# A change to a kernel

A Trainium2 kernel in raw Bass. Each change is traced through the code before it is run; then its result is given, and at the end why.

## The inputs

From the reference program:

~~~python
D_MODEL = 1024
BATCH = 1
SEQ = 1024
DEPTH = 1
HEAD_DIM = 64
D_MIX = D_MODEL
D_ATTN = D_MIX // 2
D_SGU = D_MIX - D_ATTN
N_ATTN_HEADS = D_ATTN // HEAD_DIM
N_SGU_GROUPS = D_SGU // HEAD_DIM
SGU_GROUP_DIM = D_SGU // N_SGU_GROUPS
D_IN_PROJ = 3 * D_ATTN + 2 * D_SGU
DILATED_BRANCHES = ((128, 1), (512, 4), (2048, 16))
SGU_CHUNK = 128
D_FF = 4 * D_MODEL
N_REL_BUCKETS = 32
REL_MAX_DISTANCE = 1024
RMS_EPS = 1e-6
LN_EPS = 1e-5
NEG_INF = -1e30
N_HEADS = 8
N_KV_HEADS = 2
ATTN_WIDTH = N_HEADS * HEAD_DIM
CONV_CH = D_MODEL - ATTN_WIDTH
N_IDX_HEADS = 8
IDX_DIM = 64
TOPK_MAX = 256
CONV_K = 31
D_FF_2 = 4 * D_MODEL
ROPE_THETA = 500000.0
Q_BLOCK = 128
EPS = 1e-6
SPLITS = (ATTN_WIDTH, N_KV_HEADS * HEAD_DIM, N_KV_HEADS * HEAD_DIM,
          N_IDX_HEADS * IDX_DIM, IDX_DIM, N_IDX_HEADS, 2 * CONV_CH)
D_IN = ATTN_WIDTH + 4 * N_KV_HEADS * HEAD_DIM // 2 + N_IDX_HEADS * IDX_DIM + IDX_DIM + N_IDX_HEADS + 2 * CONV_CH
_drawn_inputs = setup_inputs
def setup_inputs(seed=0):
    out = dict(first_inputs(seed))
    for name, value in second_inputs(seed + 1).items():
        if name != "x":
            out[name + "_2"] = value
    return out
def setup_inputs(seed=0):
    import zlib
    import numpy as np
    out = dict(_drawn_inputs(seed))
    spreads = {}
    factors = {'sgu_ln_b': 5.699,
     'b_ada_2': 6.038,
     'g_mix_2': 8.0,
     'conv_b_2': 56.694,
     'conv_norm_g_2': 44.689,
     'conv_norm_b_2': 64.0,
     'g_mlp_2': 8.0,
     'g_final_2': 8.408}
    for name, (base, spread) in spreads.items():
        noise = np.random.default_rng([zlib.crc32(name.encode()), seed]).standard_normal(out[name].shape)
        drawn = base * np.exp(spread * noise) if base else spread * noise
        out[name] = __import__('jax').numpy.asarray(drawn.astype(out[name].dtype))
    for name, factor in factors.items():
        out[name] = (out[name] * factor).astype(out[name].dtype)
    return out
~~~

## The kernel

This version passes the check below. Parts that the changes do not touch are left out, as marked.

~~~python
from contextlib import ExitStack
import numpy as np
import concourse.bass as bass
from concourse import mybir
F32 = mybir.dt.float32
F32R = mybir.dt.float32r
U32 = mybir.dt.uint32
U8 = mybir.dt.uint8
I32 = mybir.dt.int32
ACT = mybir.ActivationFunctionType
ALU = mybir.AluOpType
AX = mybir.AxisListType
P = 128
S = 1024
D = 1024
KT_N = D // P
HALF = 512
NT = S // P
DH = 64
HEADS = 8
ATT = HEADS * DH
D_FF = 4 * D
GROUPS = D_FF // D
TOPK = 256
TOPK_TILE = TOPK // P
CONV_K = 31
PAD = CONV_K - 1
SGU_G = 8
FAR = -1e30
HIGHEST = 3.4028234e38
# ... lines 31 to 59 left out
A_XT = A_WLO + 8192
A_XH = A_XT + 32768
A_XL = A_XH + 32768
A_R = A_XL + 32768
N_STRIP = 512
N_TABLE = 2 * S + 2 * N_STRIP
N_SCORE = sum(P * (i + 1) for i in range(TOPK_TILE, NT))
def score_at(i):
    return sum(P * (j + 1) for j in range(TOPK_TILE, i))
# ... lines 69 to 90 left out
    def __init__(self, sem, n=0):
        self.sem, self.n = sem, n
# ... lines 93 to 95 left out
    def wait(self, eng, by=0):
        self.n += by
        if self.n > 0:
            eng.wait_ge(self.sem, self.n)
def build(nc, slabs, ada, xT, vecs, lnrow, sgu_wT, rel_bias, positions, consts, hot, outT, dbg=None):
    ctx = ExitStack()
    def at(name, shape, off, dt=F32):
        return nc.alloc_sbuf_tensor_at(name, shape, dt, offset=off)
    def sem(name):
        return ctx.enter_context(nc.semaphore(name))
    vec = at("vec", [P, N_VEC], A_VEC)
    cst = at("cst", [P, N_CONST], A_CONST)
    ident, swap, ones, flip = (cst[:, n * P:(n + 1) * P] for n in range(4))
    freq = cst[:, 4 * P:4 * P + 1]
    small_at = [A_SMALL]
    def small(name, n, dt=F32):
        t = at(name, [P, n], small_at[0], dt)
        small_at[0] += -(-4 * n // 32) * 32
        assert small_at[0] <= A_RAW
        return t
# ... lines 116 to 118 left out
    XT = at("XT", [P, KT_N, S], A_XT)
    XH = at("XH", [P, KT_N, S], A_XH, F32R)
    XL = at("XL", [P, KT_N, S], A_XL, F32R)
# ... lines 122 to 147 left out
    QA = [at(f"QA{b}", [P, S], A_XH + 8192 + 4096 * b) for b in range(2)]
    QR = [at("QR0", [P, S], A_XH, F32R), at("QR1", [P, S], A_R, F32R)]
    KR = [at("KR0", [P, S], A_XH + 4096, F32R), at("KR1", [P, S], A_R + 16384, F32R)]
    PT = [at(f"PT{b}", [P, HALF], A_XL + 2048 * b) for b in range(4)]
# ... lines 152 to 160 stand in the diff
    USQ = at("USQ", [P, S], A_R + 65536 + 4096)
    RBS = at("RBS", [P, S], A_R + 65536 + 4096)
    ADA = [at(f"ADA{b}", [P, KT_N, P], A_R + 65536 + 8192 + 4096 * b) for b in range(2)]
    RED = [at(f"RED{b}", [P, P], A_R + 65536 + 16384 + 512 * b) for b in range(2)]
# ... lines 165 to 171 stand in the diff
    MASK01 = at("MASK01", [P, 3 * P], o); o += 4 * 3 * P
    A_COS = o
    COS = at("COS", [P, S], o); o += 4096
    SIN = at("SIN", [P, S], o); o += 4096
# ... lines 176 to 196 stand in the diff
    tab_spill = nc.dram_tensor("tab_spill", [HEADS * N_TABLE], F32, kind="Internal").ap()
    tiled = lambda t: t.rearrange("(k p) t -> p k t", p=P)
    xT_v, spill_v, out_v = tiled(xT), tiled(x_spill), tiled(outT)
    RB = small("RB", 8)
    var = small("var", NT)
    root = small("root", NT)
# ... lines 203 to 212 stand in the diff
    scl = small("scl", 16)
    silc = small("silc", 8)
    wi = small("wi", NT * 8)
    NQ = NT - TOPK_TILE
    sgn = small("sgn", NQ)
    need = small("need", NQ)
    most = small("most", NQ)
    cnt = small("cnt", NQ)
    keep = small("keep", NQ, U32)
    mag = small("mag", NQ, U32)
    cand = small("cand", NQ, U32)
    thr = small("thr", NQ)
# ... lines 225 to 233 left out
    x_hi, x_split = sem("x_hi"), sem("x_split")
    turned_in, turned, turn_out = sem("turned_in"), sem("turned"), sem("turn_out")
# ... lines 236 to 242 stand in the diff
    zeros_set = sem("zeros_set")
    values_ready = sem("values_ready")
    guard_scores, guard_taken = sem("guard_scores"), sem("guard_taken")
    row_ready, row_made = sem("row_ready"), sem("row_made")
# ... lines 247 to 254 stand in the diff
    xre_loaded = [sem(f"xre_loaded{b}") for b in range(4)]
    xt_ready = sem("xt_ready")
# ... lines 257 to 262 left out
    swapped, roped = sem("swapped"), sem("roped")
    raw_copied = sem("raw_copied")
    ki_doubled, wi_turned, wi_ready = sem("ki_doubled"), sem("wi_turned"), sem("wi_ready")
    idx_scores, idx_relu, idx_added, idx_masked = sem("idx_scores"), sem("idx_relu"), sem("idx_added"), sem("idx_masked")
    v2_turned, v2_ready = sem("v2_turned"), sem("v2_ready")
    cu_raw, sig_ready, glu_ready = sem("cu_raw"), sem("sig_ready"), sem("glu_ready")
    conv_ready, conv_mean, conv_centred = sem("conv_ready"), sem("conv_mean"), sem("conv_centred")
    cand_ready, act_counted = sem("cand_ready"), sem("act_counted")
    cleared, out_stored, mask01 = sem("cleared"), sem("out_stored"), sem("mask01")
    def V(name, k=0):
        c = VCOL[name] + k
# ... lines 274 to 285 stand in the diff
    def halves(h):
        a, b = slice(0, DH), slice(DH, P)
        return (b, a) if h % 2 else (a, b)
    GUARD_AHEAD = 12
    GUARD_EARLY = 10
    PV_BEHIND = 3
# ... lines 292 to 295 left out
    def far_keys(back, tile):
        c, a = divmod(tile, 2)
        first = S - 1 - c - 4 * (P * a + P - 1)
# ... lines 299 to 316 left out
    def slabs_of(eng, g0, first, last, body):
        pairs = (last - first) // 2
# ... lines 319 to 346 left out
    def _(pool):
# ... lines 348 to 441 left out
        for b in range(2):
            pool.wait_ge(ada_loaded[b], 16 * 24)
            pool.tensor_tensor(ADA[b][:, :, :], ADA[b][:, :, :],
                               silc[:, :].unsqueeze(2).broadcast_to([P, KT_N, P]), ALU.mult).then_inc(ada_prod, 1)
# ... lines 446 to 450 left out
        pool.wait_ge(x_split, 32)
        pool.wait_ge(spilled, 32)
        pool.dma_start(POSI[:, :], positions.broadcast_to([P, S])).then_inc(pos_loaded, 16)
        pool.memset(CU[:, :, 0:PAD], 0.0).then_inc(pool_seq, 1); pseq.n += 1
        pool.memset(MASK01[:, :], 0.0).then_inc(pool_seq, 1); pseq.n += 1
        pseq.wait(pool)
        for c in (0, 2):
            pool.affine_select(out=MASK01[:, c * P:(c + 1) * P], in_=MASK01[:, c * P:(c + 1) * P], compare_op=ALU.is_ge,
                               fill=-FAR, base=0, pattern=[[-1, P]], channel_multiplier=1).then_inc(mask01, 1)
        pool.wait_ge(roped, 1)
        pool.dma_start(KI[DH:P, :], KI[0:DH, :]).then_inc(ki_doubled, 16)
        for n, i in enumerate(range(TOPK_TILE, NT)):
            pool.wait_ge(idx_added, HEADS * (n + 1))
# ... lines 464 to 470 stand in the diff
            pool.dma_start(out_v[:, k, :], XT[:, k, :]).then_inc(out_stored, 16)
        pool.wait_ge(out_stored, 16 * KT_N)
    @block.scalar
    def _(act):
        aseq = Tally(act_seq)
# ... lines 476 to 478 left out
        def hi(g, b, h):
# ... lines 480 to 482 left out
            act.activation(whi[b][:, :, :].rearrange("p k n -> p (k n)"), raw[b][:, :], ACT.Copy).then_inc(hi_ready, 1)
        def hi_next(g, b, h):
            hi(g + 1, 1 - b, h + (1 if b else 0))
        def square(k, src, wait, sq=SQ):
            act.wait_ge(*wait)
# ... lines 488 to 496 left out
        def splits(n, dst, bias=None, func=ACT.Identity, scale=None):
            for k in range(n):
                t_hf.wait(act, 1)
                act.activation(XH[:, dst + k, :], HF[k % 2][:, :], ACT.Identity,
                               bias=bias(k) if bias else 0.0).then_inc(x_hi, 1)
# ... lines 502 to 570 left out
        def inverse(h):
            own, other = halves(h)
# ... lines 573 to 577 left out
        def dilated_attention():
# ... lines 579 to 583 left out
            for n in range(NT * HEADS):
# ... lines 585 to 588 left out
                act.activation(PT[n % 4][:, :], PT[n % 4][:, :], ACT.Exp).then_inc(pt_ready, 1)
# ... lines 590 to 599 left out
            sums_copy(HEADS - 1)
            inverse(HEADS - 1)
        def attended(k):
# ... lines 603 to 631 stand in the diff
                act.activation(XH[:, k0 + k, :], TPf[(base + k) % 2], ACT.Copy).then_inc(x_hi, 1)
        act.wait_ge(slab_done, 1 + OUT1)
        round_pair(0)
        turned_hi(4, 4, 16)
        dilated_attention()
        for k in range(2, 4):
            act.wait_ge(st_ready, NT * HEADS)
# ... lines 639 to 691 left out
        def step(m, func=ACT.Copy, scale=1.0, dst=None, waits=()):
# ... lines 693 to 703 left out
        for i in range(TOPK_TILE, NT):
            for h in range(HEADS):
                act.wait_ge(idx_scores, n + 1)
                if n >= 2:
                    act.wait_ge(idx_added, n - 1)
                act.activation(T2[n % 2][:, 0:P * (i + 1)], Gf[n % 2][:, 0:P * (i + 1)], ACT.Relu,
                               scale=DH ** -0.5).then_inc(idx_relu, 1)
                n += 1
        act.wait_ge(idx_added, HEADS * NQ)
        t_bit, t_counted = Tally(cand_ready), Tally(act_counted)
        def count_signs(bits):
            for _ in range(bits):
                t_bit.wait(act, 1)
                for n in ACT_TILES:
                    w = P * (TOPK_TILE + n + 1)
                    if t_counted.n >= 2:
                        act.wait_ge(act_counted, t_counted.n - 1)
                    t_counted.inc(act.activation((TK1, TK2)[t_counted.n % 2][:, 0:w],
# ... lines 722 to 727 stand in the diff
            else:
                j, gate = divmod(m - S_CONV, 2)
                if gate:
                    step(m, dst=SIG[:, :], func=ACT.Sigmoid, waits=[(glu_ready, j)] if j else [])
# ... lines 732 to 748 stand in the diff
            t_sqi.inc(act.activation(SQ2[j % 2][:, :], YC[:, j, :], ACT.Square))
        norm_root()
        for j in range(4):
            t_hf.wait(act, 1)
            if j >= 2:
                act.wait_ge(x_split, 36 + j - 1)
            act.activation(HC[j % 2][:, :], YC[:, j, :], ACT.Silu, scale=V("conv_g", j),
                           bias=V("conv_nb", j)).then_inc(act_seq, 1)
            aseq.n += 1
            aseq.wait(act)
            act.activation(XH[:, 4 + j, :], HC[j % 2][:, :], ACT.Copy).then_inc(x_hi, 1)
# ... lines 760 to 765 left out
    def _(pe):
# ... lines 767 to 795 left out
        def norm(tiles=KT_N, ssq=SSQ, dg=DG):
# ... lines 797 to 851 left out
        def turn_mixed(src, n, base, xbase, between=None):
            for k in range(n):
                if between:
                    between(k)
                if k >= 2:
                    pe.wait_ge(x_split, xbase + k - 1)
                for t in range(NT):
                    last = pe.transpose(TP[(base + k) % 2][:, t // 4, (t % 4) * P:(t % 4 + 1) * P], src(k, t), ident)
                last.then_inc(turned, 1)
# ... lines 861 to 1006 left out
        for i in range(TOPK_TILE, NT):
            for h in range(HEADS):
                at_p = slice((h % 2) * DH, (h % 2 + 1) * DH)
                if n >= 2:
                    pe.wait_ge(idx_relu, n - 1)
                for c in range(0, i + 1, 4):
                    cw = min(4, i + 1 - c) * P
                    last = pe.matmul(G[n % 2][:, c // 4, 0:cw], QI[at_p, h // 2, i * P:(i + 1) * P],
                                     KI[at_p, c * P:c * P + cw], start=True, stop=True)
                last.then_inc(idx_scores, 1)
                n += 1
        pe.wait_ge(idx_relu, n)
        for m in range(5, 19):
            g = IN2 + m
            product(g, g % 2, g // 2, XH, XL)
            if 6 <= m <= 10:
                swap_pairs(m - 1)
            if m == 11:
                pe.wait_ge(psum_free[(g - 1) % 2], (g - 1) // 2 + 2)
# ... lines 1026 to 1089 stand in the diff
                                 start=(j == 0), stop=(j == 3))
        last.then_inc(conv_mean, 1)
        norm(4, SSQ2, DG2)
        product(OUT2, OUT2 % 2, OUT2 // 2, XH, XL, x_split, 32)
# ... lines 1094 to 1098 left out
    def _(dve):
# ... lines 1100 to 1104 left out
        def seq(ins):
            d.inc(ins)
            d.wait(dve)
# ... lines 1108 to 1128 left out
        def norm(width, eps, tiles=KT_N, sq=SQ, ssq=SSQ, dg=DG, first=0):
# ... lines 1130 to 1156 left out
        def residual(src, gain, n0, behind=None):
# ... lines 1158 to 1167 left out
        for b, made in enumerate((Gf[0], Gf[1], TPf[0])):
# ... lines 1169 to 1206 left out
        def turned_values(j):
            for which in (1, 0):
                dve.wait_ge(turned, 8 + 2 * j + 2 - which)
                dve.tensor_copy(VV[:, which * NT:(which + 1) * NT, j * P:(j + 1) * P], TPf[1 - which].rearrange("p (t c) -> p t c", t=NT)).then_inc(turn_out, 1)
        for m in range(20):
# ... lines 1212 to 1219 left out
            if m == 12:
                sgu_affine(1, ALU.add)
            if 13 <= m < 17:
                gate(2 * m - 26)
                gate(2 * m - 25)
            if m >= 18:
# ... lines 1226 to 1254 stand in the diff
                    between(k)
                dve.wait_ge(turned, base + k + 1)
                dve.wait_ge(x_hi, xbase + k + 1)
                dve.tensor_tensor(XL[:, k0 + k, :], TPf[(base + k) % 2], XH[:, k0 + k, :].bitcast(F32),
                                  ALU.subtract).then_inc(x_split, 1)
        def guard(p):
# ... lines 1261 to 1268 left out
            dve.tensor_tensor_reduce(out=JUNK1[:, :], in0=flat(guard_out(p)), in1=BIAS[h % 2][:, 896 - i * P:896 - i * P + S], scale=1.0,
                                     scalar=HIGHEST, op0=ALU.add, op1=ALU.min,
                                     accum_out=nega[:, col:col + 1]).then_inc(guard_taken, 1)
# ... lines 1272 to 1305 left out
        norm(D, RMS_EPS, first=7)
# ... lines 1307 to 1368 left out
        norm(D, RMS_EPS, KT_N, SQF, SSQF, DGF, first=7)
# ... lines 1370 to 1417 left out
        tiles = [(n, i, SC[:, score_at(i):score_at(i + 1)]) for n, i in enumerate(range(TOPK_TILE, NT))]
        t_bit, t_counted = Tally(cand_ready), Tally(act_counted)
        def count(which, op, level):
            for r, n in enumerate(which):
                if r >= 2:
                    dve.wait_ge(dve_seq, d.n - 1)
                _, i, sc = tiles[n]
                d.inc(dve.tensor_scalar(JUNK[:, r % 2, 0:P * (i + 1)], sc, level(n), None, op, ALU.add,
                                        accum_out=cnt[:, n:n + 1]))
# ... lines 1427 to 1445 left out
        def select_bit(bit):
            t_bit.inc(dve.tensor_scalar(cand[:, :], mag[:, :], 1 << bit, None, ALU.bitwise_or))
            t_bit.wait(dve)
            count(DVE_TILES, ALU.is_lt, lambda n: cand[:, n:n + 1].bitcast(F32))
            t_counted.wait(dve, len(ACT_TILES))
            seq(dve.tensor_tensor(keep[:, :], cnt[:, :], most[:, :], ALU.is_le))
            seq(dve.copy_predicated(mag[:, :], keep[:, :], cand[:, :]))
        def select_next():
            half_ulp = 2.0 ** -24 * (1 + 2.0 ** -23)
            magf = mag[:, :].bitcast(F32)
            seq(dve.scalar_tensor_tensor(out=above_mag[:, :], in0=magf, scalar=half_ulp, in1=magf, op0=ALU.mult,
                                         op1=ALU.add))
            count(ACT_TILES, ALU.is_ge, lambda n: above_mag[:, n:n + 1])
# ... lines 1459 to 1478 stand in the diff
            lo(IN2 + m + 1, (IN2 + m + 1) % 2)
            if 6 <= m <= 10:
# ... lines 1481 to 1487 stand in the diff
                dve.wait_ge(psum_free[g % 2], g // 2 + 2)
                dve.tensor_tensor(CU[:, j, PAD:PAD + S], CU[:, j, PAD:PAD + S], SIG[:, :], ALU.mult).then_inc(glu_ready, 1)
            for _ in range(bits_beside.get(m, 0)):
                select_bit(bits.pop(0))
            if m == 17:
                select_next()
# ... lines 1494 to 1551 stand in the diff
                                     op1=ALU.add).then_inc(conv_centred, 1)
        norm(ATT, RMS_EPS, 4, SQ2, SSQ2, DG2)
        for j in range(4):
            t_hf.inc(dve.tensor_tensor(YC[:, j, :], YC[:, j, :], TPf[0], ALU.mult))
        for j in range(4):
            dve.wait_ge(x_hi, 36 + j + 1)
            dve.tensor_tensor(XL[:, 4 + j, :], HC[j % 2][:, :], XH[:, 4 + j, :].bitcast(F32), ALU.subtract).then_inc(x_split, 1)
        dve.wait_ge(x_back, 16)
        for m in range(8):
# ... lines 1561 to 1563 left out
            dve.scalar_tensor_tensor(out=XT[:, m, :], in0=Gf[g % 2], scalar=mod[:, 16 + m:17 + m], in1=XT[:, m, :],
                                     op0=ALU.mult, op1=ALU.add).then_inc(psum_free[g % 2], 1)
            if m:
                add_square(m - 1)
        norm(D, RMS_EPS, first=7)
        split_norm(lambda k: scl[:, 8 + k:9 + k], lambda k: mod[:, 24 + k:25 + k], 40)
        ffn(FFN2, 1, lambda k: mod[:, 40 + k:41 + k])
        norm(D, RMS_EPS, KT_N, SQF, SSQF, DGF, first=7)
# ... lines 1572 to 1582 left out
def kernel(**inputs):
# ... lines 1584 to 1628 left out
    for name in arrays:
        arrays[name] = np.ascontiguousarray(arrays[name])
        args.append(nc.dram_tensor(name, arrays[name].shape, mybir.dt.from_np(arrays[name].dtype), kind="ExternalInput").ap())
    args.append(nc.dram_tensor("outT", (D, S), F32, kind="ExternalOutput").ap())
# ... lines 1633 to 1636 left out
~~~

## The check

Each version is built for the chip and then run in the instruction-level simulator with its race detector on. The run must end, and the outputs must be finite and agree with the reference within bounds. A version can fail by a data race, a semaphore race, a deadlock, NaN or inf, wrong values, a read of memory that it has not written, or a refusal by the build. The simulator fills memory that was never written with NaN and refuses most reads of bytes that still belong to an earlier tile.

## Change 1, to the kernel above

~~~diff
--- before.py
+++ after.py
@@ -152,9 +152,6 @@
     OL = [at(f"OL{b}", [P, S], A_XL + 8192 + 4096 * b) for b in range(2)]
     VONE = [at(f"VONE{b}", [P, 2 * NT, P], A_R + 32768 + 8192 * b) for b in range(2)]
     ATTN = [KT[:, 1, :]] + [QT[:, k, :] for k in range(1, 4)]
-    PB = [at(f"PB{b}", [P, S], A_XH + 4096 * b) for b in range(3)]
-    PTS = [at(f"PTS{b}", [P, S], A_XH + 24576 + 4096 * b) for b in range(2)]
-    NATA = at("NATA", [P, NT, ATT], A_XL + 16384)
     UH = at("UH", [P, KT_N, S], A_R, F32R)
     UL = at("UL", [P, KT_N, S], A_R + 32768, F32R)
     RELU = at("RELU", [P, S], A_R + 65536)
@@ -165,7 +162,7 @@
     o = A_R
     QT2 = at("QT2", [P, 4, S], o); o += 16384
     KT2 = at("KT2", [P, S], o); o += 4096
-    V2 = at("V2", [P, NT, P], o); o += 4096
+    o += 4096
     QI = at("QI", [P, 4, S], o); YC = at("YC", [P, 4, S], o); o += 16384
     KI = at("KI", [P, S], o); o += 4096
     SC = at("SC", [P, N_SCORE], o); o += 4 * N_SCORE
@@ -176,21 +173,32 @@
     T2 = [at(f"T2_{b}", [P, S], o + 4096 * b) for b in range(2)]; o += 8192
     T1 = at("T1", [P, S], o); o += 4096
     assert o <= nc.sbuf_usable_end
-    QS2 = [at(f"QS2_{h}", [P, S], at_h, F32R) for h, at_h in enumerate(
-        [A_XH + 12288 + 4096 * n for n in range(3)] + [A_XL + 4096 * n for n in range(4)] + [A_R + 40960])]
+    M2 = [at(f"M2_{r}", [P, 4, S], A_XH + 16384 * r, F32R) for r in range(2)]
     KS2 = [at(f"KS2_{r}", [P, S], A_COS + 4096 * r, F32R) for r in range(2)]
     KL2 = at("KL2", [P, S], A_COS + 8192, F32R)
-    SQ2 = [at(f"SQ2_{b}", [P, S], A_R + 4096 * b) for b in range(2)]
-    SSQ2 = at("SSQ2", [P, S], A_R + 8192)
-    DG2 = at("DG2", [P, NT, P], A_R + 12288)
+    PRO = [at(f"PRO{b}", [P, S], A_COS + 12288 + 4096 * b) for b in range(2)]
+    VO2 = [at(f"VO2_{r}", [P, NT, P], at_r) for r, at_r in enumerate((A_R + 40960, A_R + 20480))]
+    MASKR = at("MASKR", [P, 3 * P], A_XL + 26624, F32R)
+    PT2 = [at(f"PT2_{b}", [P, HALF], A_XL + 2048 * b) for b in range(4)]
+    OL2 = [at(f"OL2_{b}", [P, HALF], A_XL + 8192 + 2048 * b) for b in range(2)]
+    INV = [at(f"INV{b}", [P, HALF], A_XL + 12288 + 2048 * b) for b in range(2)]
+    DGM = [at(f"DGM{b}", [P, 4, P], A_XL + 16384 + 2048 * b, F32R) for b in range(2)]
+    RANK = at("RANK", [P, S], A_XL + 20480)
+    JUNK2 = at("JUNK2", [P, S], A_XL + 24576, mybir.dt.bfloat16)
+    SQ2 = [at(f"SQ2_{b}", [P, S], A_COS + 4096 * b) for b in range(2)]
+    SSQ2 = at("SSQ2", [P, S], A_COS + 8192)
+    DG2 = at("DG2", [P, NT, P], A_COS + 12288)
     HC = [at(f"HC{b}", [P, S], A_R + 45056 + 4096 * b) for b in range(2)]
     o = A_XT
     CU = at("CU", [P, 4, S + PAD], o); o += 16 * (S + PAD)
-    SIG = at("SIG", [P, S], o); o += 4096
+    SIG = at("SIG", [P, S], o); A_SIG = o; o += 4096
     JUNK = at("JUNK", [P, 2, S], o, U8); o += 2 * S
     TK1 = at("TK1", [P, S], o); POSI = at("POSI", [P, S], o, I32); o += 4096
     TK2 = at("TK2", [P, S], o); o += 4096
+    UNIT = at("UNIT", [P, P], o, F32R); o += 512
+    MINUS = at("MINUS", [P, P], o, F32R); o += 512
     assert o <= A_XH
+    MK = [at(f"MK{b}", [P, S], at_b, F32R) for b, at_b in enumerate((A_R + 16384, A_SIG))]
     G = [nc.alloc_psum_tensor(f"G{b}", [P, 2, HALF], F32) for b in range(2)]
     TP = [nc.alloc_psum_tensor(f"TP{b}", [P, 2, HALF], F32) for b in range(2)]
     x_spill = nc.dram_tensor("x_spill", [D, S], F32, kind="Internal").ap()
@@ -203,10 +211,8 @@
     y0 = small("y0", NT)
     aa = small("aa", NT)
     rstd = small("rstd", NT)
-    negm = small("negm", 3)
+    least_col = small("least_col", 8 * NT)
     nega = small("nega", 2 * NT)
-    den = small("den", 4)
-    rden = small("rden", 2)
     bn6 = small("bn6", NT * 6)
     mv = small("mv", NT * 2)
     mod = small("mod", 48)
@@ -236,7 +242,6 @@
     sq_ready, sq_used = sem("sq_ready"), sem("sq_used")
     stat_ready, var_ready, root_ready = sem("stat_ready"), sem("var_ready"), sem("root_ready")
     diag_ready, spread_ready, hf_ready = sem("diag_ready"), sem("spread_ready"), sem("hf_ready")
-    scores_ready, masked, exped = sem("scores_ready"), sem("masked"), sem("exped")
     strip_loaded = [sem(f"strip_loaded{b}") for b in range(2)]
     row_loaded = [sem(f"row_loaded{b}") for b in range(2)]
     rounded, operands_ready, ones_set = sem("rounded"), sem("operands_ready"), sem("ones_set")
@@ -247,8 +252,11 @@
     st_ready, st_taken, pt_ready, pt_used = sem("st_ready"), sem("st_taken"), sem("pt_ready"), sem("pt_used")
     sums_out = sem("sums_out")
     inverse_ready, att_scaled = sem("inverse_ready"), sem("att_scaled")
-    half_turned, pt_a, pt_b = sem("half_turned"), sem("pt_a"), sem("pt_b")
-    pv_done, att_out = sem("pv_done"), sem("att_out")
+    least_scores, least_taken, shift_ready = sem("least_scores"), sem("least_taken"), sem("shift_ready")
+    s2_ready, p2_ready, p2_used = sem("s2_ready"), sem("p2_ready"), sem("p2_used")
+    sums2_out, inverse2_ready, att2_scaled = sem("sums2_out"), sem("inverse2_ready"), sem("att2_scaled")
+    consts_ready, ones2_set = sem("consts_ready"), sem("ones2_set")
+    tap_first, tap_made, tap_added, taps_half = sem("tap_first"), sem("tap_made"), sem("tap_added"), sem("taps_half")
     stack_hi, stack_lo = sem("stack_hi"), sem("stack_lo")
     mixed_ready, mixed_mm, gated = sem("mixed_ready"), sem("mixed_mm"), sem("gated")
     dve_seq, act_seq, pool_seq = sem("dve_seq"), sem("act_seq"), sem("pool_seq")
@@ -274,12 +282,24 @@
         return vec[:, c:c + 1]
     flat = lambda t: t[:, :, :].rearrange("p a b -> p (a b)")
     Gf, TPf = [flat(t) for t in G], [flat(t) for t in TP]
-    UNITS = [(i, h, i + 1) for i in range(NT) for h in range(HEADS)]
-    n_b = [0]
-    n_half = [0]
-    for _, _, w in UNITS:
-        n_b.append(n_b[-1] + (w > 4))
-        n_half.append(n_half[-1] + 1 + (w > 4))
+    UNITS2 = [(i, r) for i in range(NT) for r in range(2)]
+    STEPS = [(u, c) for u, (i, r) in enumerate(UNITS2) for c in range(i + 1)]
+    last_step = [max(n for n, (v, _) in enumerate(STEPS) if v == u) for u in range(len(UNITS2))]
+    MIN_AHEAD = 2
+    def least_by(n):
+        u, c = STEPS[n]
+        return min(4 * (u + MIN_AHEAD) + 4 * (c + 1) // (UNITS2[u][0] + 1), 4 * len(UNITS2))
+    def least_out(p):
+        i = UNITS2[p // 4][0]
+        return TPf[0][:, (p % 2) * HALF:(p % 2) * HALF + (i + 1) * P] if i < 4 else TPf[0][:, 0:(i + 1) * P]
+    POOL_TAPS = [(0, 0, CONV_K), (1, 0, CONV_K), (2, 15, CONV_K)]
+    pool_taps = [(j, tap) for j, first, end in POOL_TAPS for tap in range(max(first, 1), end)]
+    TAPS_BESIDE, TAPS_AHEAD = 3, 26
+    def taps_by(n):
+        return min(TAPS_AHEAD + (n + 1) * (len(pool_taps) - TAPS_AHEAD) // len(STEPS), len(pool_taps))
+    dve_taps = [(2, tap) for tap in range(15)] + [(3, tap) for tap in range(CONV_K)]
+    TAPS_OF_UNIT = [(0, 0, 0, 1, 2, 4, 6, 10)[i] for i, r in UNITS2]
+    assert sum(TAPS_OF_UNIT) == len(dve_taps)
     ACT_TILES, DVE_TILES = (1, 2, 5), (0, 3, 4)
     bits_beside = {m: 2 if m <= 10 else 3 for m in range(5, 18)}
     bits_beside[17] = BITS - sum(v for m, v in bits_beside.items() if m < 17)
@@ -464,7 +484,51 @@
             c = score_at(i) + P * i
             pool.affine_select(out=SC[:, c:c + P], in_=SC[:, c:c + P], compare_op=ALU.is_ge,
                                fill=LOWEST, base=0, pattern=[[-1, P]], channel_multiplier=1).then_inc(idx_masked, 1)
-        pool.wait_ge(conv_ready, 4)
+        pool.wait_ge(idx_scores, HEADS * NQ)
+        for r in range(2):
+            pool.memset(VO2[r][:, :, DH:P], 1.0).then_inc(ones2_set, 1)
+        added, scaled = [0], [0]
+        def add_taps(upto):
+            while added[0] < upto:
+                a = added[0]
+                j, tap = pool_taps[a]
+                pool.wait_ge(tap_made, a + 1)
+                if a:
+                    pool.wait_ge(tap_added, a)
+                if scaled[0]:
+                    pool.wait_ge(att2_scaled, scaled[0])
+                if tap == 1:
+                    pool.wait_ge(tap_first, j + 1)
+                if tap == 15 and j == 2:
+                    pool.wait_ge(taps_half, 1)
+                pool.tensor_tensor(YC[:, j, :], YC[:, j, :], PRO[a % 2][:, :], ALU.add).then_inc(tap_added, 1)
+                added[0] += 1
+        def scale_unit(u):
+            i, r = UNITS2[u]
+            pool.wait_ge(inverse2_ready, u + 1)
+            pool.wait_ge(tap_added, added[0])
+            for odd in range(2):
+                if u or odd:
+                    pool.wait_ge(att2_scaled, 2 * u + odd)
+                by_head = lambda t: t[0:DH, :].rearrange("p (j q) -> p j q", j=4)[:, odd::2, :]
+                own = slice(odd * DH, (odd + 1) * DH)
+                pool.tensor_tensor(QT2[own, 2 * r:2 * r + 2, i * P:(i + 1) * P], by_head(OL2[u % 2]), by_head(INV[u % 2]),
+                                   ALU.mult).then_inc(att2_scaled, 1)
+                scaled[0] += 1
+        add_taps(TAPS_AHEAD)
+        pool.wait_ge(stack_lo, 4)
+        for n in range(len(STEPS)):
+            for u in range(len(UNITS2)):
+                if last_step[u] + PV_BEHIND == n:
+                    scale_unit(u)
+            add_taps(taps_by(n))
+        for u in range(len(UNITS2)):
+            if last_step[u] + PV_BEHIND >= len(STEPS):
+                scale_unit(u)
+        pool.wait_ge(conv_ready, 1)
+        pool.wait_ge(tap_added, len(pool_taps))
+        pool.wait_ge(s2_ready, len(STEPS))
+        pool.wait_ge(shift_ready, len(UNITS2))
         pool.dma_start(XT[:, :, :], spill_v).then_inc(x_back, 16)
         for k in range(KT_N):
             pool.wait_ge(hf_ready, N_HF_BEFORE_OUT + k + 1)
@@ -603,29 +667,6 @@
             act.wait_ge(guard_scores, 6 * NT)
             act.wait_ge(att_scaled, 2 * k + 2)
             act.activation(XH[:, k, :], ATTN[k], ACT.Copy).then_inc(x_hi, 1)
-        def attention(n0, n1):
-            def exp(n):
-                w = UNITS[n][2] * P
-                act.wait_ge(masked, n + 1)
-                act.activation(PB[n % 3][:, 0:w], PB[n % 3][:, 0:w], ACT.Exp, bias=negm[:, n % 3:n % 3 + 1], scale=-1.0,
-                               accum_out=den[:, n % 4:n % 4 + 1]).then_inc(exped, 1)
-            def copy_a(n):
-                w = min(UNITS[n][2], 4) * P
-                act.wait_ge(half_turned, n_half[n] + 1)
-                if n >= 2:
-                    act.wait_ge(pv_done, n - 1)
-                act.activation(PTS[n % 2][:, 0:w], TPf[0][:, 0:w], ACT.Copy).then_inc(pt_a, 1)
-            def copy_b(n):
-                w = UNITS[n][2] * P
-                if w > 4 * P:
-                    act.wait_ge(half_turned, n_half[n + 1])
-                    act.activation(PTS[n % 2][:, 4 * P:w], TPf[0][:, 4 * P:w], ACT.Copy).then_inc(pt_b, 1)
-            for n in range(n0, n1 + 2):
-                if n >= n0 + 2:
-                    copy_a(n - 2)
-                    copy_b(n - 2)
-                if n < n1:
-                    exp(n)
         def turned_hi(k0, n, base):
             for k in range(n):
                 act.wait_ge(turned, base + k + 1)
@@ -722,6 +763,22 @@
                                                  SC[:, score_at(TOPK_TILE + n):score_at(TOPK_TILE + n + 1)], ACT.Sign,
                                                  scale=-1.0, bias=cand[:, n:n + 1].bitcast(F32),
                                                  accum_out=cnt[:, n:n + 1]))
+        made = [0]
+        def make_taps(upto):
+            while made[0] < upto:
+                a = made[0]
+                j, tap = pool_taps[a]
+                if tap == 1:
+                    act.wait_ge(glu_ready, j + 1)
+                    act.activation(YC[:, j, :], CU[:, j, 0:S], ACT.Identity, scale=V("conv_w", j * CONV_K),
+                                   bias=V("conv_b", j)).then_inc(tap_first, 1)
+                if tap == 15 and j == 2:
+                    act.wait_ge(glu_ready, 3)
+                if a >= 2:
+                    act.wait_ge(tap_added, a - 1)
+                act.activation(PRO[a % 2][:, :], CU[:, j, tap:tap + S], ACT.Identity,
+                               scale=V("conv_w", j * CONV_K + tap), bias=0.0).then_inc(tap_made, 1)
+                made[0] += 1
         for m in range(5, N_IN2):
             if m < S_CONV:
                 step(m, dst=T2[m % 2][:, :], scale=-DH ** -0.5 if m < S_K else 1.0, waits=[(roped, m - 1)])
@@ -732,17 +789,48 @@
                 else:
                     step(m, dst=CU[:, j, PAD:PAD + S])
             count_signs(bits_beside.get(m, 0))
+            if m == 12:
+                act.wait_ge(roped, 10)
+                for r in range(2):
+                    for at_p in halves(r):
+                        act.activation(KS2[r][at_p, :], KT2[halves(r)[0], :], ACT.Copy).then_inc(stack_hi, 1)
+                act.activation(UNIT[:, :], ident, ACT.Copy).then_inc(consts_ready, 1)
+                act.activation(MINUS[:, :], ones, ACT.Copy, scale=-1.0).then_inc(consts_ready, 1)
+            if m >= 14:
+                make_taps(TAPS_BESIDE * (m - 13))
         act.wait_ge(slab_done, 1 + OUT2)
-        act.wait_ge(roped, 10)
-        act.wait_ge(v2_ready, 1)
+        act.wait_ge(mask01, 2)
+        act.activation(MASKR[:, :], MASK01[:, :], ACT.Copy).then_inc(consts_ready, 1)
         for r in range(2):
-            for at_p in halves(r):
-                act.activation(KS2[r][at_p, :], KT2[halves(r)[0], :], ACT.Copy).then_inc(stack_hi, 1)
-        for h in range(HEADS):
-            own = halves(h // 4)[0]
-            act.activation(QS2[h][own, :], QT2[own, h % 4, :], ACT.Copy).then_inc(stack_hi, 1)
-        attention(0, 64)
-        turned_hi(0, 4, 20)
+            own = halves(r)[0]
+            act.activation(M2[r][own, :, :], QT2[own, :, :], ACT.Copy).then_inc(stack_hi, 1)
+        act.preload_act_table_set("natural_log_exp_and_others")
+        make_taps(TAPS_AHEAD)
+        def sums_inverse(u):
+            act.wait_ge(p2_used, last_step[u] + 1)
+            if u >= 2:
+                act.wait_ge(att2_scaled, 2 * (u - 1))
+            act.activation(OL2[u % 2][:, :], TP[1][:, u % 2, :], ACT.Copy).then_inc(sums2_out, 1)
+            act.wait_ge(sums2_out, u + 1)
+            act.activation(OL2[u % 2][DH:P, :], OL2[u % 2][DH:P, :], ACT.Ln).then_inc(act_seq, 1)
+            aseq.n += 1
+            aseq.wait(act)
+            act.activation(INV[u % 2][0:DH, :], OL2[u % 2][DH:P, :], ACT.Exp, scale=-1.0).then_inc(inverse2_ready, 1)
+        for n in range(len(STEPS)):
+            act.wait_ge(s2_ready, n + 1)
+            if n >= 4:
+                act.wait_ge(p2_used, n - 3)
+            act.activation(PT2[n % 4][:, :], G[n % 4 // 2][:, n % 2, :], ACT.Exp, scale=-1.0).then_inc(p2_ready, 1)
+            for u in range(len(UNITS2)):
+                if last_step[u] + PV_BEHIND == n:
+                    sums_inverse(u)
+            make_taps(taps_by(n))
+        for u in range(len(UNITS2)):
+            if last_step[u] + PV_BEHIND >= len(STEPS):
+                sums_inverse(u)
+        act.wait_ge(att2_scaled, 2 * len(UNITS2))
+        for k in range(4):
+            act.activation(XH[:, k, :], QT2[:, k, :], ACT.Copy).then_inc(x_hi, 1)
         for j in range(4):
             act.wait_ge(conv_centred, j + 1)
             act.wait_ge(sq_used, t_sqi.n - 1)
@@ -1026,64 +1114,63 @@
                 for t in range(NT):
                     last = pe.transpose(TP[1][:, t // 4, (t % 4) * P:(t % 4 + 1) * P], T2[0][:, t * P:(t + 1) * P], ident)
                 last.then_inc(v2_turned, 1)
-        def attention(n0, n1, ops):
-            def scores(n):
-                i, h, w = UNITS[n]
-                pairs, _ = ops(i, h)
-                if n >= n0 + 2:
-                    pe.wait_ge(masked, n - 1)
-                for c in range(0, w, 4):
-                    cw = min(4, w - c) * P
-                    for r, (q, k) in enumerate(pairs):
-                        last = pe.matmul(G[n % 2][:, c // 4, 0:cw], q, k[:, c * P:c * P + cw],
-                                         start=(r == 0), stop=(r == len(pairs) - 1))
-                last.then_inc(scores_ready, 1)
-            def turns(n):
-                w = UNITS[n][2]
-                pe.wait_ge(exped, n + 1)
-                for half in range(2 if w > 4 else 1):
-                    if half and n_b[n]:
-                        pe.wait_ge(pt_b, n_b[n])
-                    elif n:
-                        pe.wait_ge(pt_a, n)
-                    for c in range(4 * half, min(w, 4 * half + 4)):
-                        last = pe.transpose(TP[0][:, half, (c % 4) * P:(c % 4 + 1) * P],
-                                            PB[n % 3][:, c * P:(c + 1) * P], ident)
-                    last.then_inc(half_turned, 1)
-            def values(n):
-                i, h, w = UNITS[n]
-                v = ops(i, h)[1]
-                pe.wait_ge(pt_a, n + 1)
-                if w > 4:
-                    pe.wait_ge(pt_b, n_b[n + 1])
-                if n >= 2:
-                    pe.wait_ge(att_out, n - 1)
-                for c in range(w):
-                    last = pe.matmul(TP[1][:, n % 2, 0:DH], PTS[n % 2][:, c * P:(c + 1) * P], v(c),
-                                     start=(c == 0), stop=(c == w - 1))
-                last.then_inc(pv_done, 1)
-            for n in range(n0, n1 + 3):
-                if n < n1:
-                    scores(n)
-                if n0 + 2 <= n < n1 + 2:
-                    turns(n - 2)
-                if n >= n0 + 3:
-                    values(n - 3)
-        def ops2(i, h):
-            own, tile = halves(h // 4)[0], slice(i * P, (i + 1) * P)
-            if i == 0:
-                pe.wait_ge(stack_hi, 4 + h + 1)
-                pe.wait_ge(stack_lo, 2 + h + 1)
-            return (((QS2[h][:, tile], KS2[h // 4]), (QS2[h][own, tile], KL2[own, :])),
-                    lambda c: V2[:, c, (h // 4) * DH:(h // 4 + 1) * DH])
-        pe.wait_ge(roped, 10)
-        pe.wait_ge(v2_ready, 1)
-        pe.wait_ge(glu_ready, 4)
-        attention(0, 64, ops2)
-        pe.wait_ge(att_out, 64)
-        turn_mixed(lambda k, t: NATA[:, t, k * P:(k + 1) * P], 4, 20, 32)
-        pe.wait_ge(x_split, 36)
-        pe.wait_ge(conv_ready, 4)
+        def least(p):
+            u, j = divmod(p, 4)
+            i, r = UNITS2[u]
+            if p in (0, 4):
+                pe.wait_ge(stack_lo, 2 + r + 1)
+            if i < 4 and p >= 2:
+                pe.wait_ge(least_taken, p - 1)
+            elif i >= 4:
+                pe.wait_ge(least_taken, p)
+            for c in range(0, i + 1, 4):
+                cw = min(4, i + 1 - c) * P
+                last = pe.matmul(least_out(p)[:, c * P:c * P + cw], M2[r][:, j, i * P:(i + 1) * P], KS2[r][:, c * P:c * P + cw],
+                                 start=True, stop=True)
+            last.then_inc(least_scores, 1)
+        def scores_by_key2(n):
+            u, c = STEPS[n]
+            i, r = UNITS2[u]
+            own, tile, keys = halves(r)[0], slice(i * P, (i + 1) * P), slice(c * P, (c + 1) * P)
+            if c == 0:
+                pe.wait_ge(shift_ready, u + 1)
+            if n >= 4:
+                pe.wait_ge(p2_ready, n - 3)
+            mask = MASKR[:, (i and P) + c * P:(i and P) + (c + 1) * P] if i < TOPK_TILE else MK[i % 2][:, keys]
+            out = G[n % 4 // 2][:, n % 2, :]
+            pe.matmul(out, KS2[r][:, keys], M2[r][:, :, tile], start=True, stop=False)
+            pe.matmul(out, KL2[own, keys], M2[r][own, :, tile], start=False, stop=False)
+            pe.matmul(out, MINUS[:, :], DGM[u % 2][:, :, :], start=False, stop=False)
+            pe.matmul(out, mask, UNIT[:, :].unsqueeze(1).broadcast_to([P, 4, P]), start=False, stop=True).then_inc(s2_ready, 1)
+        def weighted_values2(n):
+            u, c = STEPS[n]
+            i, r = UNITS2[u]
+            pe.wait_ge(p2_ready, n + 1)
+            if n == 0:
+                pe.wait_ge(v2_ready, 2)
+                pe.wait_ge(ones2_set, 2)
+            if c == 0 and u >= 2:
+                pe.wait_ge(sums2_out, u - 1)
+            pe.matmul(TP[1][:, u % 2, :], VO2[r][:, c, :], PT2[n % 4][:, :], start=(c == 0), stop=(c == i)).then_inc(p2_used, 1)
+        def sparse_attention():
+            pe.wait_ge(roped, 10)
+            pe.wait_ge(consts_ready, 3)
+            for p in range(4 * MIN_AHEAD):
+                least(p)
+            done = 4 * MIN_AHEAD
+            for n in range(len(STEPS) + PV_BEHIND):
+                if n < len(STEPS):
+                    scores_by_key2(n)
+                if n >= PV_BEHIND:
+                    weighted_values2(n - PV_BEHIND)
+                if n < len(STEPS):
+                    for p in range(done, least_by(n)):
+                        least(p)
+                    done = least_by(n)
+        sparse_attention()
+        pe.wait_ge(sums2_out, len(UNITS2))
+        pe.wait_ge(tap_added, len(pool_taps))
+        pe.wait_ge(conv_ready, 1)
         for half in range(2):
             for j in range(4):
                 last = pe.matmul(TP[1][:, half, :], ones, YC[:, j, half * HALF:(half + 1) * HALF],
@@ -1226,29 +1313,6 @@
                 turned_values(m - 18)
         turned_values(2)
         turned_values(3)
-        def attention(n0, n1, bias_of, meanwhile=None):
-            def mask(n):
-                i, h, w = UNITS[n]
-                bias = bias_of(n)
-                dve.wait_ge(scores_ready, n + 1)
-                if n >= 3:
-                    dve.wait_ge(half_turned, n_half[n - 2])
-                dve.tensor_tensor_reduce(out=PB[n % 3][:, 0:w * P], in0=Gf[n % 2][:, 0:w * P], in1=bias, scale=1.0,
-                                         scalar=HIGHEST, op0=ALU.add, op1=ALU.min,
-                                         accum_out=negm[:, n % 3:n % 3 + 1]).then_inc(masked, 1)
-            def out(n):
-                i, h, _ = UNITS[n]
-                dve.wait_ge(pv_done, n + 1)
-                seq(dve.reciprocal(rden[:, n % 2:n % 2 + 1], den[:, n % 4:n % 4 + 1]))
-                dve.tensor_scalar(NATA[:, i, h * DH:(h + 1) * DH], TP[1][:, n % 2, 0:DH], rden[:, n % 2:n % 2 + 1], None,
-                                  ALU.mult).then_inc(att_out, 1)
-            for n in range(n0, n1 + 3):
-                if n < n1:
-                    mask(n)
-                if n >= n0 + 3:
-                    out(n - 3)
-                if meanwhile:
-                    meanwhile(n - n0)
         def turned_lo(k0, n, base, xbase, between=None):
             for k in range(n):
                 if between:
@@ -1459,20 +1523,30 @@
             for n in ACT_TILES:
                 seq(dve.tensor_tensor(keep[:, n:n + 1], cnt[:, n:n + 1], need[:, n:n + 1], ALU.is_ge))
                 seq(dve.copy_predicated(mag[:, n:n + 1], keep[:, n:n + 1], above_mag[:, n:n + 1].bitcast(U32)))
-        def select_masks():
-            seq(dve.tensor_tensor(thr[:, :], mag[:, :].bitcast(F32), sgn[:, :], ALU.mult))
-            for n, i, sc in tiles:
-                w = P * (i + 1)
-                above, equal, rank = TK1[:, 0:w], TK2[:, 0:w], T1[:, 0:w]
-                seq(dve.tensor_scalar(sc, sc, sgn[:, n:n + 1], None, ALU.mult))
-                dve.tensor_scalar(equal, sc, thr[:, n:n + 1], None, ALU.is_equal)
-                seq(dve.tensor_scalar(above, sc, thr[:, n:n + 1], None, ALU.is_gt, ALU.add, accum_out=cnt[:, n:n + 1]))
-                seq(dve.tensor_scalar(need[:, n:n + 1], cnt[:, n:n + 1], -1.0, float(TOPK), ALU.mult, ALU.add))
-                seq(dve.tensor_tensor_scan(rank, equal, equal, 0.0, ALU.add, ALU.max))
-                seq(dve.scalar_tensor_tensor(out=equal, in0=rank, scalar=need[:, n:n + 1], in1=equal, op0=ALU.is_le,
-                                             op1=ALU.mult))
-                seq(dve.scalar_tensor_tensor(out=sc, in0=equal, scalar=-1.0, in1=above, op0=ALU.add, op1=ALU.add))
-                seq(dve.tensor_scalar(sc, sc, FAR, None, ALU.mult))
+        def select_mask(i):
+            n = i - TOPK_TILE
+            sc = SC[:, score_at(i):score_at(i + 1)]
+            w = P * (i + 1)
+            above, equal, rank = TK1[:, 0:w], TK2[:, 0:w], RANK[:, 0:w]
+            seq(dve.tensor_scalar(sc, sc, sgn[:, n:n + 1], None, ALU.mult))
+            dve.tensor_scalar(equal, sc, thr[:, n:n + 1], None, ALU.is_equal)
+            seq(dve.tensor_scalar(above, sc, thr[:, n:n + 1], None, ALU.is_gt, ALU.add, accum_out=cnt[:, n:n + 1]))
+            seq(dve.tensor_scalar(need[:, n:n + 1], cnt[:, n:n + 1], -1.0, float(TOPK), ALU.mult, ALU.add))
+            seq(dve.tensor_tensor_scan(rank, equal, equal, 0.0, ALU.add, ALU.max))
+            seq(dve.scalar_tensor_tensor(out=equal, in0=rank, scalar=need[:, n:n + 1], in1=equal, op0=ALU.is_le,
+                                         op1=ALU.mult))
+            seq(dve.scalar_tensor_tensor(out=sc, in0=equal, scalar=-1.0, in1=above, op0=ALU.add, op1=ALU.add))
+            if i >= TOPK_TILE + 2:
+                dve.wait_ge(s2_ready, last_step[UNITS2.index((i - 2, 1))] + 1)
+            seq(dve.tensor_scalar(MK[i % 2][:, 0:w], sc, FAR, None, ALU.mult))
+        def key_low(r):
+            own = halves(r)[0]
+            dve.wait_ge(stack_hi, 2 * r + 1)
+            dve.tensor_tensor(KL2[own, :], KT2[own, :], KS2[r][own, :].bitcast(F32), ALU.subtract).then_inc(stack_lo, 1)
+        def query_low(r):
+            own, other = halves(r)
+            dve.wait_ge(stack_hi, 4 + r + 1)
+            dve.tensor_tensor(M2[r][other, :, :], QT2[own, :, :], M2[r][own, :, :].bitcast(F32), ALU.subtract).then_inc(stack_lo, 1)
         bits = list(range(BITS - 1, -1, -1))
         select_sign()
         for m in range(5, 19):
@@ -1481,7 +1555,11 @@
                 rope(m - 1, QT2[:, m - 6, :] if m < 10 else KT2[:, :])
             if m == 11:
                 dve.wait_ge(v2_turned, 1)
-                dve.tensor_copy(V2[:, :, :].rearrange("p t c -> p (t c)"), TPf[1]).then_inc(v2_ready, 1)
+                for r in range(2):
+                    dve.tensor_copy(VO2[r][:, :, 0:DH], TPf[1].rearrange("p (t c) -> p t c", t=NT)[:, :, r * DH:(r + 1) * DH]).then_inc(v2_ready, 1)
+            if m == 13:
+                for r in range(2):
+                    key_low(r)
             if m >= 13 and m % 2 == 1:
                 j = (m - 13) // 2
                 g = IN2 + m - 1
@@ -1494,58 +1572,61 @@
         g = IN2 + 18
         dve.wait_ge(psum_free[g % 2], g // 2 + 2)
         dve.tensor_tensor(CU[:, 3, PAD:PAD + S], CU[:, 3, PAD:PAD + S], SIG[:, :], ALU.mult).then_inc(glu_ready, 1)
-        select_masks()
-        def key_low(r):
-            own = halves(r)[0]
-            dve.wait_ge(stack_hi, 2 * r + 1)
-            dve.tensor_tensor(KL2[own, :], KT2[own, :], KS2[r][own, :].bitcast(F32), ALU.subtract).then_inc(stack_lo, 1)
-        def query_low(h):
-            own, other = halves(h // 4)
-            dve.wait_ge(stack_hi, 4 + h + 1)
-            dve.tensor_tensor(QS2[h][other, :], QT2[own, h % 4, :], QS2[h][own, :].bitcast(F32),
-                              ALU.subtract).then_inc(stack_lo, 1)
+        seq(dve.tensor_tensor(thr[:, :], mag[:, :].bitcast(F32), sgn[:, :], ALU.mult))
         for r in range(2):
-            key_low(r)
-        for h in range(2):
-            query_low(h)
+            query_low(r)
+        def least_taken_by(p):
+            i = UNITS2[p // 4][0]
+            if p == 0:
+                dve.wait_ge(mask01, 2)
+            bias = MK[i % 2][:, 0:(i + 1) * P].bitcast(F32) if i >= TOPK_TILE else MASK01[:, i * P:i * P + (i + 1) * P]
+            dve.wait_ge(least_scores, p + 1)
+            if p:
+                dve.wait_ge(least_taken, p)
+            dve.tensor_tensor_reduce(out=JUNK2[:, 0:(i + 1) * P], in0=least_out(p), in1=bias, scale=1.0, scalar=HIGHEST,
+                                     op0=ALU.add, op1=ALU.min, accum_out=least_col[:, p:p + 1]).then_inc(least_taken, 1)
+        def shift(u):
+            dve.wait_ge(least_taken, 4 * u + 4)
+            if u >= 2:
+                dve.wait_ge(s2_ready, last_step[u - 2] + 1)
+            dve.tensor_tensor(DGM[u % 2][:, :, :], ident.unsqueeze(1).broadcast_to([P, 4, P]),
+                              least_col[:, 4 * u:4 * u + 4].unsqueeze(2).broadcast_to([P, 4, P]), ALU.mult).then_inc(shift_ready, 1)
         dve.wait_ge(glu_ready, 4)
         dve.wait_ge(pool_seq, 2)
-        conv0 = d.n
-        taps = [(tap, j) for tap in range(CONV_K) for j in range(4)]
-        done = {}
-        per_unit = [[2, 2, 2, 3, 4, 5, 6, 7][UNITS[n][0]] for n in range(64)]
-        until = [0]
-        for twice in per_unit:
-            until.append(until[-1] + twice)
-        assert until[-1] >= 2 * len(taps)
-        def conv(step):
-            if step + 2 < HEADS:
-                query_low(step + 2)
-            if step >= len(per_unit):
-                return
-            for tap, j in taps[until[step] // 2:until[step + 1] // 2]:
+        tap_done = {}
+        def conv_taps(first, end):
+            for k in range(first, end):
+                j, tap = dve_taps[k]
                 w = V("conv_w", j * CONV_K + tap)
                 src = CU[:, j, tap:tap + S]
                 if tap == 0:
                     ins = dve.tensor_scalar(YC[:, j, :], src, w, V("conv_b", j), ALU.mult, ALU.add)
                 else:
-                    dve.wait_ge(dve_seq, done[j])
+                    dve.wait_ge(dve_seq, tap_done[j])
                     ins = dve.scalar_tensor_tensor(out=YC[:, j, :], in0=src, scalar=w, in1=YC[:, j, :], op0=ALU.mult,
                                                    op1=ALU.add)
-                if tap == CONV_K - 1:
+                if (j, tap) == (2, 14):
+                    ins.then_inc(taps_half, 1)
+                elif (j, tap) == (3, CONV_K - 1):
                     ins.then_inc(conv_ready, 1)
                 else:
                     d.inc(ins)
-                    done[j] = d.n
-        def bias2(n):
-            i = UNITS[n][0]
-            if i >= TOPK_TILE:
-                return SC[:, score_at(i):score_at(i + 1)]
-            if n == 0:
-                dve.wait_ge(mask01, 2)
-            return MASK01[:, 0:P] if i == 0 else MASK01[:, P:3 * P]
-        attention(0, 64, bias2, conv)
-        turned_lo(0, 4, 20, 32)
+                    tap_done[j] = d.n
+        for u in range(-MIN_AHEAD, len(UNITS2)):
+            ahead = u + MIN_AHEAD
+            if ahead < len(UNITS2):
+                if UNITS2[ahead][0] >= TOPK_TILE and UNITS2[ahead][1] == 0:
+                    select_mask(UNITS2[ahead][0])
+                for p in range(4 * ahead, 4 * ahead + 4):
+                    least_taken_by(p)
+                shift(ahead)
+            if u >= 0:
+                conv_taps(sum(TAPS_OF_UNIT[:u]), sum(TAPS_OF_UNIT[:u + 1]))
+        dve.wait_ge(att2_scaled, 2 * len(UNITS2))
+        dve.wait_ge(p2_used, len(STEPS))
+        for k in range(4):
+            dve.wait_ge(x_hi, 32 + k + 1)
+            dve.tensor_tensor(XL[:, k, :], QT2[:, k, :], XH[:, k, :].bitcast(F32), ALU.subtract).then_inc(x_split, 1)
         dve.wait_ge(conv_mean, 1)
         for j in range(4):
             dve.scalar_tensor_tensor(out=YC[:, j, :], in0=TPf[1], scalar=-1.0 / ATT, in1=YC[:, j, :], op0=ALU.mult,
~~~

### Trace

1. The hunks, in order.
- Drops `PB`, `PTS`, `NATA`, `V2`.
- `M2` (two 16 KiB float32r tiles at `A_XH`) replaces `QS2`. Adds `PRO`, `VO2`, `MASKR`, `PT2`, `OL2`, `INV`, `DGM`, `RANK`, `JUNK2`, `UNIT`, `MINUS`, `MK`. Moves `SQ2`, `SSQ2`, `DG2` to `A_COS`.
- `least_col` replaces `negm`, `den`, `rden`. Old attention semaphores go, new ones come.
- Schedules: `UNITS2` (16 units), `STEPS` (72), 75 `pool_taps`, 46 `dve_taps`.
- Pool: ones into `VO2`, tap adds into `YC`, `scale_unit` into `QT2`, more waits before the `XT` reload.
- Act: `make_taps`, earlier `KS2` copies, `MASKR`, `M2`, exp from `G` into `PT2`, `sums_inverse`.
- PE: `least` into `TP[0]`, scores into `G`, values into `TP[1]`.
- DVE: `select_mask` into `MK`, `key_low` at m=13, `least_taken_by`, `shift`, `conv_taps`, `XL` lows.

2. Addresses from `A_R`: `QT2` 0, `KT2` 16384, gap 20480, `QI`/`YC` 24576, `KI` 40960, `SC` 45056. `N_SCORE` = 128·33 = 4224 words, ending at 61952. `MASK01` ends at 63488 = `A_COS`. `T2[0]` is `A_COS`+8192, `T2[1]` +12288, `T1` +16384. So `KL2` lies on `T2[0]`, `PRO[0]` on `T2[1]`, `PRO[1]` on `T1`, `VO2[0]` on `KI`, `MK[0]` on `KT2`, `MK[1]` on `SIG`. In `A_XT`: 16864+4096+2048+4096+4096+1024 = 32224 ≤ 32768. In `XL`, `JUNK2` covers 24576–26624 and `MASKR` starts at 26624; nothing overlaps.

3. Is `VO2[0]` written while PE still reads `KI`? Pool waits on `idx_scores` ≥ 48. The DVE copy waits on `v2_turned`, a later PE instruction, and the Trainium skill, PSUM page, states that matmuls complete in program order. Both are covered. The two writers use disjoint columns.

4. Is `KL2` written over `T2[0]` while the V transpose reads it? `key_low` at m=13 follows DVE's `wait_ge(v2_turned, 1)`, which closes it. `KS2` over `COS`/`SIN` follows `roped` ≥ 10. `PRO[0]` is first written at m=14, after that same act wait. `PRO[1]` lies on `T1`, whose users in `rope` are left out. `select_mask` now uses `RANK` in place of `T1`.

5. Do the tap counts line up? `pool_taps` = 30+30+16 = 76, which corrects the 75 of step 1. `TAPS_OF_UNIT` sums to 2·23 = 46, as asserted. With a=0 at m=14, act waits on `glu_ready` ≥ 1, given at DVE m=13. `YC[:,0]` lies on `QI`, and act passed `idx_added` ≥ 48 earlier. `taps_by(n)` = 26 + (n+1)·50//72. Tap (1,1) is a=30. Tap (2,15) is a=60, needing (n+1)·50//72 ≥ 35, first at n=50.

6. Can the wait on `taps_half` deadlock? Cumulative DVE taps by unit: u6 1, u7 2, u8 4, u9 6, u10 10, u11 14, u12 20. Tap (2,14) runs in DVE trip u=12, after `shift(14)`, which waits on `s2_ready` ≥ `last_step[12]`+1. Unit 12 starts at step 42 and has 7 steps, so `s2_ready` ≥ 49 is needed. `select_mask(7)` needs only unit 11, `s2_ready` ≥ 42.
Pool blocks at a=60 in trip n=50. Act makes a=60 at n=50. It makes a=61 at n=51 (52·50//72 = 36), needing `tap_added` ≥ 60, which is met. It makes a=62 at n=53 (54·50//72 = 37), needing 61.
Exps through step 53 therefore run freely. DVE also needs `least` 56–59, issued by `least_by` during unit 12, by step 48. `sums_inverse(12)` at n=51 needs `att2_scaled` ≥ 22, unit 10, scaled at pool n=38. PE step 49 needs `shift(13)` from DVE trip 11. The cycle stays open.

7. Do the `TP[0]` uses collide? For i<4 the banks alternate by p%2 behind `least_taken` ≥ p−1. For i≥4 both banks are used behind `least_taken` ≥ p. At p=32 this waits for all earlier reads. The width at i=3 is 512, one bank. Does `least` read the fresh `M2`? p=0 waits on `stack_lo` ≥ 3 and p=4 on ≥ 4; the increments come in DVE order, key 1–2, query 3–4. `stack_hi` is KS2 1–4 and M2 5–6, matching `4 + r + 1`. `key_low(1)` waits on ≥ 3, the copy to `own`. The `other` copy (4) is covered for PE through ≥ 5.

8. Do `M2`, `MASKR` and the DVE writes into `XH`/`XL` overrun the last projection's reads? Act waits on `slab_done` ≥ 1+`OUT2` first, a line kept in place. DVE's `query_low` waits on `stack_hi` ≥ 5, which orders `JUNK2`, `DGM` and `RANK` as well. PE writes `G[0]` at step 0 after `consts_ready` ≥ 3, whose third increment follows act's last `step` reads in the strict FIFO queue.

9. Is `MK` overwritten too early or read too early? `MK[0]` on `KT2` is first written in trip u=2, after `least_taken_by` and after `stack_hi` ≥ 6, so act's `KT2` reads are done. `MK[1]` on `SIG` follows `glu_ready` ≥ 4. For i≥4 the wait on the last score step of unit (i−2,1) covers PE. DVE's `least_taken_by` reads of the old mask are covered by `shift`'s `least_taken` wait. PE reads the new mask behind `shift_ready` ≥ u+1, after `seq`. `JUNK2` writes chain on `least_taken` ≥ p.

10. Are the mask slices right? For DVE, i=0 takes 0:128 and i=1 takes 128:384. For PE, `(i and P)` gives 128 for i=1. The mask is [query, key] as lhsT, multiplied by the identity, giving [key, query]. `MINUS`ᵀ·`DGM` gives −least per query column. The scores are negated, the mask adds +1e30 (`-1·FAR`), and `Exp` with scale −1 gives exp(s−max) or 0. `KS2` holds hi on both halves against hi+lo in `M2`, plus `KL2`·hi.

11. Are the score and value rings ordered? `G` bank n%4 is rewritten after `p2_ready` ≥ n−3. `PT2[n%4]` waits on `p2_used` ≥ n−3, and PE issues value n−4 at trip n−1. `TP[1]` bank u%2 waits on `sums2_out` ≥ u−1. `OL2`/`INV` wait on `att2_scaled` ≥ 2(u−1). Rows 64–127 hold sums ≥ about 1, so `Ln` is finite.

12. Does `scale_unit` match the layout? Head 4r+j with j=odd, odd+2 goes to slab 2r+j//2, half `odd`. Feature 64h gives slab h//2, which agrees. Both inputs start at partition 0. The write into `QT2` follows `stack_lo` ≥ 4, after DVE's reads, and act's reads through `stack_hi`. Pool-to-pool steps all wait on `tap_added` or `att2_scaled`.

13. The tail. `XH[:,k]` over `M2` follows `att2_scaled` ≥ 32, downstream of all scores. `XL` lows wait on `p2_used` ≥ 72 and `att2_scaled`. `x_hi` runs 33–36 and `x_split` reaches 36, as with the removed `turned_hi`/`turned_lo`. `SQ2` over `KS2`/`KL2` follows `conv_centred`. `DG2` over `PRO[0]` follows `tap_added` ≥ 76 through PE. The `XT` reload over `CU`, `MK[1]`, `UNIT` waits on `conv_ready`, `tap_added`, `s2_ready` ≥ 72 and `shift_ready`. Any later use of `turned`, now four lower, is not printed.

14. Weighing. No printed line yields a fault. Left unsettled are `preload_act_table_set`, the broadcast float32r moving operand, and accuracy through `Ln`/`Exp`, where the shift cancels in the ratio. The riskiest new access is pool's add into `YC[:,2]` after DVE's taps, closed by `pool.wait_ge(taps_half, 1)`, which step 6 finds free of a cycle. The forecast is a pass.

Verdict before the run: it passes the check (chance of passing: 62 in 100).

### Result

The version passed the check. It also gave the right result on a Trainium2 chip.

## Why change 1 passed

A near version read memory that it had not written, or went out of bounds:

~~~text
RuntimeError: Attempt to read data for sbuf tensor MASK01_120 (id: 77) accessed memory that's potentially conflicting with
  - MASKR_136 (line 103, 
~~~

From that version to this one (the hunks that bear on the fault; 9 others are left out):

~~~diff
--- before.py
+++ after.py
@@ -179,6 +179,5 @@
     PRO = [at(f"PRO{b}", [P, S], A_COS + 12288 + 4096 * b) for b in range(2)]
     VO2 = [at(f"VO2_{r}", [P, NT, P], at_r) for r, at_r in enumerate((A_R + 40960, A_R + 20480))]
-    SCR = at("SCR", [P, N_SCORE], A_R + 45056, F32R)
-    MASKR = at("MASKR", [P, 3 * P], A_R + 45056 + 4 * N_SCORE, F32R)
+    MASKR = at("MASKR", [P, 3 * P], A_XL + 26624, F32R)
     PT2 = [at(f"PT2_{b}", [P, HALF], A_XL + 2048 * b) for b in range(4)]
     OL2 = [at(f"OL2_{b}", [P, HALF], A_XL + 8192 + 2048 * b) for b in range(2)]
@@ -789,6 +795,4 @@
                     for at_p in halves(r):
                         act.activation(KS2[r][at_p, :], KT2[halves(r)[0], :], ACT.Copy).then_inc(stack_hi, 1)
-                act.wait_ge(mask01, 2)
-                act.activation(MASKR[:, :], MASK01[:, :], ACT.Copy).then_inc(consts_ready, 1)
                 act.activation(UNIT[:, :], ident, ACT.Copy).then_inc(consts_ready, 1)
                 act.activation(MINUS[:, :], ones, ACT.Copy, scale=-1.0).then_inc(consts_ready, 1)
@@ -796,4 +800,6 @@
                 make_taps(TAPS_BESIDE * (m - 13))
         act.wait_ge(slab_done, 1 + OUT2)
+        act.wait_ge(mask01, 2)
+        act.activation(MASKR[:, :], MASK01[:, :], ACT.Copy).then_inc(consts_ready, 1)
         for r in range(2):
             own = halves(r)[0]
~~~

The new transposed scores need the causal mask as a float32r matmul operand, `MASKR`, while DVE's `least_taken_by` still reads `MASK01` as bias for i < `TOPK_TILE`. The two names must not share bytes.

The near version placed `MASKR` at `A_R + 45056 + 4 * N_SCORE`. `SC` starts at `A_R`+45056 and holds 4224 words, so it ends at `A_R`+61952, exactly where `MASK01` begins; both are `[P, 3 * P]`. `act.activation(MASKR[:, :], MASK01[:, :], ACT.Copy)` therefore rewrote those 1536 bytes per partition under the name `MASKR`. The message names this pair. The rule is the simulator's: most reads of bytes last written under another tile's name are refused. The message does not name the instruction; the reader is likely the `tensor_tensor_reduce` in `least_taken_by` at p=0.

The line that holds is `MASKR = at("MASKR", [P, 3 * P], A_XL + 26624, F32R)`, directly behind `JUNK2` (24576 to 26624). Since `XL` feeds the projections, the copy stands behind `act.wait_ge(slab_done, 1 + OUT2)`; what that count covers is in left-out lines. The same hunk drops `SCR`, which lay on `SC`; its uses are in the hunks left out. Whether the in-place copy harms a chip is not run.

The trace in hindsight. Steps 2, 8 and 9 decided it: `MASKR` and `MK` lie apart from their sources `MASK01` and `SC`, written behind the waits quoted. The trace never asked why `MASKR` must stay off `MASK01`.

Step 1's "75 `pool_taps`" is false: 30+30+16 = 76, as step 5 corrects. Step 13's "`SQ2` over `KS2`/`KL2`" is inexact: `SQ2` covers `A_COS` to `A_COS`+8192, which is `KS2` alone, and `KL2` lies under `SSQ2`. Its remark on `turned` holds: the printed calls that remain come before this stage, and no later one is printed.

Step 4 rested on the left-out `rope`, step 8 on the left-out `slab_done` increments and `step`. The build, the simulator pass and the chip run settle step 14's doubts: `preload_act_table_set`, the broadcast float32r operand, and `Ln`/`Exp` accuracy for these inputs.

To carry over. When a change adds a float32r copy of a tile at a hand-computed offset, add up the offsets to see whether it lands on its source, and list every later read under the old name. If the copy moves onto another live region, find the wait that ends that region's earlier use.
